# A change to a kernel

A Trainium2 kernel in raw Bass. Each change is traced through the code before it is run; then its result is given, and at the end why.

## The inputs

From the reference program:

~~~python
D_MODEL = 1024
BATCH = 1
SEQ = 256
DEPTH = 2
HEAD_DIM = 64
H_GDN = (3 * D_MODEL) // (8 * HEAD_DIM)
H_MOBA = D_MODEL // (4 * HEAD_DIM)
H_MLSTM = D_MODEL // HEAD_DIM - H_GDN - H_MOBA
W_GDN = H_GDN * HEAD_DIM
W_MOBA = H_MOBA * HEAD_DIM
W_MLSTM = H_MLSTM * HEAD_DIM
MIX_WIDTH = W_GDN + W_MOBA + W_MLSTM
CONV_WIDTH = 4
GDN_CHUNK = 64
MLSTM_CHUNK = 64
MOBA_BLOCK = 256
MOBA_TOPK = 3
MOBA_Q_BLOCK = 128
D_FF = 2816
N_SUB = 3
ALPHA = (2 * DEPTH) ** 0.25
BETA_INIT = (8 * DEPTH) ** -0.25
ADA_INIT = 0.1
LN_EPS = 1e-5
NORM_EPS = 1e-6
IN_SIZES = [3 * W_GDN, H_GDN, H_GDN, W_GDN,
            3 * W_MOBA,
            2 * W_MLSTM, W_MLSTM, H_MLSTM, H_MLSTM, W_MLSTM]
IN_SPLITS = [int(s) for s in np.cumsum(IN_SIZES)[:-1]]
D_IN = int(sum(IN_SIZES))
GRID_W = 64
CTX_LEN = 256
N_MIXERS = 4
Q_BLOCK = 128
ROPE_BASE = 10000.0
EPS = 1e-6
F32 = jnp.float32
MLA_HEADS = 16
MLA_Q_RANK = 384
MLA_KV_RANK = 256
MLA_NOPE = 64
MLA_ROPE = 32
MLA_V = 64
GLA_HEADS = 4
def setup_inputs(seed=0):
    out = dict(first_inputs(seed))
    for name, value in second_inputs(seed + 1).items():
        if name != "x":
            out[name + "_2"] = value
    return out
def setup_inputs(seed=0):
    import zlib
    import numpy as np
    out = dict(_drawn_inputs(seed))
    spreads = {}
    factors = {'ada_b': 3.015,
     'gdn_norm': 8.0,
     'mlstm_i_bias': 8.0,
     'mlstm_norm': 7.971,
     'ada_b_2': 2.808,
     'norm_g_2': 2.798,
     'mla_q_norm_2': 8.0,
     'mla_w_uq_2': 3.043,
     'mla_kv_norm_2': 8.0,
     'gla_b_gf_2': 7.374,
     'gla_b_gb_2': 8.0,
     'gla_o_norm_2': 5.885}
    for name, (base, spread) in spreads.items():
        noise = np.random.default_rng([zlib.crc32(name.encode()), seed]).standard_normal(out[name].shape)
        drawn = base * np.exp(spread * noise) if base else spread * noise
        out[name] = __import__('jax').numpy.asarray(drawn.astype(out[name].dtype))
    for name, factor in factors.items():
        out[name] = (out[name] * factor).astype(out[name].dtype)
    return out
~~~

## The kernel

This version passes the check below. Parts that the changes do not touch are left out, as marked.

~~~python
from contextlib import ExitStack
import numpy as np
import concourse.bass as bass
from concourse import mybir
ALU = mybir.AluOpType
ACT = mybir.ActivationFunctionType
AX = mybir.AxisListType
F32 = mybir.dt.float32
F32R = mybir.dt.float32r
P = 128
T = 256
D = 1024
# ... lines 13 to 24 left out
MLA_H, MLA_DK = 16, 96
# ... lines 26 to 43 left out
COLS = {}
_at = 0
for _name, _n in [("c", 8), ("c2", 16), ("ada_b", 144), ("ada_b2", 48), ("ln_g", 48), ("ln_b", 48),
# ... lines 47 to 54 left out
for _name, _n in [("ident", 128), ("ones", 256), ("blk", 128), ("pairs64", 6 * 64), ("halves", 448),
# ... lines 56 to 64 left out
        self.semaphore, self.found, self.count = semaphore, found, 0
# ... lines 66 to 70 left out
def build(nc, stream, cols_in, tab_in, wg_in, xt_in, ct_in, out, marks):
    found, order = {}, []
    with ExitStack() as ctx:
# ... lines 74 to 92 left out
        mod = sb("mod", [P, 2, 48])
# ... lines 94 to 104 left out
        PS = ctx.enter_context(nc.psum_tensor("ps", [P, 8, 512], F32))
        tensor_done, scalar_done = sem("tensor_done"), sem("scalar_done")
        vector_done, gpsimd_done = sem("vector_done"), sem("gpsimd_done")
# ... lines 108 to 113 left out
        def step(*key):
            return marks[key][1] if marks else 1
# ... lines 116 to 121 left out
        def bank(b, lo=0, hi=512):
            return PS[:, b, lo:hi]
# ... lines 124 to 127 left out
        def table(name, lo=0, n=None):
            a, m = TAB[name]
            return tab[:, a + lo:a + lo + (m - lo if n is None else n)]
        def col(name, i=0, n=1):
            a, _ = COLS[name]
            return cols[:, a + i:a + i + n]
        def tiles(ap, n):
            return ap.rearrange("p (t n) -> p t n", n=n)
        def over(ap, k):
            return ap.unsqueeze(1).to_broadcast([ap.shape[0], k, ap.shape[1]])
        def each(ap, n):
            return ap.unsqueeze(2).to_broadcast([ap.shape[0], ap.shape[1], n])
        wg = table("rope")[0:48, :]
        ident = table("ident")
        ones = table("ones", 0, 128)
        blk = table("blk")
# ... lines 144 to 196 left out
        k_rot, q_rot = table("neg_t"), table("neg_q")
# ... lines 198 to 210 left out
        a_qd = [a_b[d][0] for d in range(2)]
        a_kq = W(1024, 2048)
        a_e = [W(13312 + 2048 * i, 2048) for i in range(2)]
        a_kd, a_kdt = [W(18944 + 1024 * d, 1024) for d in range(2)], [W(20992 + 1024 * d, 1024) for d in range(2)]
        a_o, a_sq = W(13312, 2048), W(15360, 2048)
        a_y = tiles(W(7168, 2048), 256)
        a_rs = tab[:, TAB["neg_t"][0]:TAB["neg_t"][0] + 1024]
        a_end, a_tot = small[:, 40:44], small[:, 44:48]
        def tree_bank(li):
# ... lines 220 to 225 stand in the diff
            return GATE + p // 2 if m in SPLIT_MODS and p % 2 and p < 8 else None
        def is_late(m, ch):
            return m in SPLIT_MODS and ch >= GATE
        def by_rows(m, ch):
            return m == 0 and ch < GATE
# ... lines 231 to 237 stand in the diff
            if is_late(m, ch):
                return tiles(W(7168, 512), 256)
# ... lines 240 to 248 stand in the diff
            if in_slot(m, ch):
                return ring[:, found["chunk_no", "ada", m, ch][1] % RING, 0:256]
            return mod_acc(m, ch)[:, 2 * i]
        def mod_prod(m, ch):
            return ring[:, found["chunk_no", "ada", m, ch][1] % RING, :]
        block = ctx.enter_context(nc.Block())
        @block.tensor
        def _(eng):
            done = Steps(tensor_done, found)
            last = [None]
# ... lines 259 to 264 stand in the diff
                if parity:
                    last[0].then_inc(tensor_done, 1)
                    done.named()
                    eng.wait_ge(tensor_done, done.count)
            def take(*tag):
                held[0] = n = len(order)
                found[("chunk_no",) + tag] = ("", n)
                order.append(tag)
                eng.wait_ge(landed[n % RING], loads(n))
# ... lines 274 to 285 left out
            def leave(*tag):
                found[("chunk_no",) + tag] = ("", len(order))
                order.append(tag)
            def mod_cols(m, ch):
                eng.wait_ge(*step_of("modsum", m, ch))
                n = 1 if m < 6 else 2
                if ch == 0 and m:
                    eng.wait_ge(vector_done, step("mod", m - 1))
                late = 32 if is_late(m, ch) else 0
                for t in range(2):
                    for i in range(n):
                        c = (2 * ch + t) * n + i + late
                        mm(bank(7, c, c + 1), mod_sum(m, ch, i)[:, P * t:P * t + P], ones[:, 0:1], True, True)
                last[0].then_inc(tensor_done, 1)
                done.named("modcol", m, ch)
                if in_slot(m, ch):
                    found["chunk", found["chunk_no", "ada", m, ch][1]] = found["modcol", m, ch]
                if ch == 11:
                    found["modps", m] = found["modcol", m, ch]
            def ffn(l, f):
# ... lines 306 to 312 left out
                for p in range(12):
                    if p < FT // 2:
                        for j in (2 * p, 2 * p + 1):
# ... lines 316 to 341 left out
                            if j % 2 == 0 and late_ada(m, p):
                                leave("ada", m, late_ada(m, p))
                    if p >= 1:
# ... lines 345 to 359 left out
                                for i in range(2):
                                    if t == 0:
                                        eng.wait_ge(vector_done, step("h", m, 2 * p - 2 + i))
                                    down(i, t)
                                if t % 2 and t < KT - 1:
                                    last[0].then_inc(tensor_done, 1)
                                    done.named("accb", m, t // 2)
                        j = 2 * p - 1
# ... lines 368 to 378 stand in the diff
                    eng.wait_ge(scalar_done, step("sqc"))
                    for t in range(KT):
                        mm(bank(6, 0, 256), ones, sq_c[:, t], t == 0, t == KT - 1)
                    last[0].then_inc(tensor_done, 1)
                    done.named("ms2c")
                for t in range(KT):
                    eng.wait_ge(vector_done, step("res", m, t))
# ... lines 386 to 398 stand in the diff
                def head(ap, h, c=None):
                    a = ap[64 * (h % 2):64 * (h % 2) + 64, h // 2, :]
                    return a if c is None else a[:, P * c:P * c + P]
                def half(o, h):
                    return o[64 * (h % 2):64 * (h % 2) + 64, :]
                def project(o, w, ch, t, first=False):
                    for k in range(KT):
                        if first:
# ... lines 407 to 411 left out
                def weights(i, ch):
                    w = tiles(take("win", l, ch), 256)
                    if i in MIXER_ADA:
                        leave("ada", m + 1, MIXER_ADA[i])
                    return w
                held_w = [None, None]
                def part(name):
# ... lines 419 to 423 left out
                    if s in MOD_AT:
                        mod_cols(m + 1, MOD_AT[s])
                    elif s - 2 in MOD_AT and MOD_AT[s - 2] == GATE - 1:
                        eng.wait_ge(vector_done, step("mod", m + 1))
                    if kind == "p":
                        ch, t = [int(x) for x in what.split(".")]
                        if t == 0:
                            held_w[:] = [weights(6 + WIN_LATER.index(ch), ch), held[0]]
# ... lines 432 to 437 left out
                    elif kind == "q":
                        ch, o = int(what), beside(s, 256)
                        w = weights(6 + WIN_LATER.index(ch), ch)
# ... lines 441 to 464 left out
                    elif kind == "lm":
                        p = int(what)
                        for h in (2 * p, 2 * p + 1):
                            mm(half(beside(s, 256), h), each(ident[:, ROW_I + h:ROW_I + h + 1], 64)[:, 0, :], r_nm, True, True, free=True)
                    elif kind == "lb":
                        h = int(what)
                        mm(beside(s, 256), each(ident[:, ROW_I + h:ROW_I + h + 1], 128)[:, 0, :], r_max, True, True)
# ... lines 472 to 477 left out
                    else:
# ... lines 479 to 481 left out
                        for n in range(2):
                            for st in range(2):
                                for h in pair:
                                    o = half(bank(0, 256 * n, 256 * n + 256), h)
                                    lhs = ones[:, 0:64] if n else vt[:, st, 256 + 64 * h:256 + 64 * h + 64]
# ... lines 487 to 498 left out
                for i, ch in enumerate(WIN_FIRST):
# ... lines 500 to 504 left out
                    if i == 2:
                        mod_cols(m + 1, 0)
                    if i == 4:
# ... lines 508 to 514 left out
                        mod_cols(m + 1, 1)
# ... lines 516 to 522 left out
                for t in range(3):
                    mm(banks(4, 1536)[:, 256 * t:256 * t + 256],
                       table("pair", P * t, P)[ROW_B:ROW_B + 32, :], r_beta[ROW_B:ROW_B + 32, :], True, True)
                row_tile(1)
                for t in range(3):
                    mm(banks(4, 1536)[:, 768 + 256 * t:1024 + 256 * t],
                       table("pair", P * t, P)[0:32, :], r_cs[0:32, :], True, True)
# ... lines 530 to 533 left out
                for h in range(6):
                    mm(banks(1, 1536)[:, 256 * h:256 * h + 256], each(ident[0:32, h:h + 1], 128)[:, 0, :], r_cs[0:32, :], True, True)
# ... lines 536 to 617 left out
                def tt(h, c):
                    return g_tt[:, P * (2 * h + c):P * (2 * h + c) + P]
# ... lines 620 to 700 left out
            def mla():
# ... lines 702 to 708 left out
                            eng.wait_ge(scalar_done, step("xx6", k))
                        o = bank(n % 6) if cs == slice(0, 512) else bank(n % 6, cs.start, cs.stop)
                        mm(o, w[:, k, P * (n % 2):P * (n % 2) + P], xa[:, k, cs], k == 0, k == KT - 1)
                def ended(n):
                    if n % 2:
                        release()
                        found["in2", m, n] = found["chunk", held[0]]
                    else:
                        last[0].then_inc(tensor_done, 1)
# ... lines 718 to 724 stand in the diff
                        for k in range(2):
                            at = 256 * (g % 2) + P * i
                            mm(b, w[:, k, at:at + P], cq[:, 3 + k, :], k == 0, k == 1)
                    else:
                        for t in range(2):
                            for k in range(2):
                                at = P * (2 * i - 4 + t)
                                mm(b[:, 256 * t:256 * t + 256], cq[:, 3 + k, at:at + P], w[:, k, 512 + 256 * (g % 2):768 + 256 * (g % 2)], k == 0, k == 1)
                    if g % 2 and i == 3:
# ... lines 734 to 746 left out
                def queries(h):
# ... lines 748 to 751 left out
                    if h:
                        eng.wait_ge(vector_done, step("q_read", h - 1))
# ... lines 754 to 762 left out
                def scores(h):
                    eng.wait_ge(vector_done, step("q_read", h))
# ... lines 765 to 812 left out
                for i in range(2):
                    w = tiles(take("mla_in", i), 256)
                    early.append((w, held[0]))
                    ada(i)
                    for n in (2 * i, 2 * i + 1):
                        unit(n, w, CS)
                    if i == 0:
                        for t in range(KT):
                            eng.wait_ge(*step_of("sqx", t // 4))
# ... lines 822 to 834 stand in the diff
                    if i < 6:
                        ada(i)
                    if i == 5:
                        next_keys(0)
                    for n in (2 * i, 2 * i + 1):
                        if n >= 6:
                            eng.wait_ge(*step_of("in2_read", m, n - 6))
                        unit(n, w, slice(0, 512))
                        held[0] = mine
                        ended(n)
                        if n == 5:
                            for t in range(3):
                                eng.wait_ge(scalar_done, step("cqsq", t))
                                mm(bank(6), ones, tiles(cq_sq, 512)[:, t], t == 0, t == 2)
                            last[0].then_inc(tensor_done, 1)
                            done.named("cqsum", 0)
                        if n == 6:
                            eng.wait_ge(vector_done, step("cqe", 0))
                            for t in range(3, 5):
                                eng.wait_ge(scalar_done, step("cqsq", t))
                                mm(bank(6), ones, tiles(cq_sq, 512)[:, t], t == 3, t == 4)
                            last[0].then_inc(tensor_done, 1)
                            done.named("cqsum", 1)
                        if n >= 10:
                            if n == 10:
                                eng.wait_ge(vector_done, step("cqe", 1))
                                eng.wait_ge(vector_done, step("cqn", m))
                            else:
# ... lines 863 to 869 stand in the diff
                for n in range(8, 14):
                    eng.wait_ge(*step_of("in2_read", m, n))
                eng.wait_ge(vector_done, step("mod", 7))
                eng.wait_ge(scalar_done, step("k_rope"))
                def first_terms(lo, hi):
                    if lo == 0:
                        state["out_no"] = take_both("wout2", 0, 0)
                        eng.wait_ge(vector_done, step("olow", 0))
                        eng.wait_ge(vector_done, step("q_read", MLA_H - 1))
# ... lines 879 to 885 left out
                for h in range(MLA_H + 1):
                    if h < MLA_H:
# ... lines 888 to 892 left out
                    if h + 2 < MLA_H:
# ... lines 894 to 905 left out
                def next_sums(first):
                    for t in (first, first + 1):
                        eng.wait_ge(scalar_done, step("sq7", t))
                        mm(bank(6), ones, tiles(sq2, 512)[:, t], t == 0, t == KT - 1, free=True)
                for ch in range(4):
# ... lines 911 to 916 left out
                    for t in range(2):
# ... lines 918 to 922 left out
                            eng.wait_ge(vector_done, step("res2", m, n - 4))
                        at = slice(P * t, P * t + P)
                        for k in range(KT if n else 0):
                            mm(bank(b), hi[:, k, at], heads_hi(k), k == 0, False, free=True)
                            mm(bank(b), lo[:, k, at], heads_hi(k), False, False, free=True)
                            mm(bank(b), hi[:, k, at], whi_xa[:, k, :], False, k == KT - 1, free=True)
                        if t == 0:
                            last[0].then_inc(tensor_done, 1)
# ... lines 931 to 941 stand in the diff
                def where(u):
                    if u < 10:
                        return u % 6
                    if u < 18:
                        return (u - 10) % 4
                    return {18: 4, 19: 5, 20: 6, 21: 7, 22: 6, 23: 7, 24: 6}[u]
                def freed(u):
                    before = {18: 16, 19: 17, 20: 18, 21: 19, 22: 20, 23: 21, 24: 22}
                    return before.get(u, u - 6 if u < 10 else u - 4)
# ... lines 951 to 1109 left out
                for h in range(4):
                    for dvh in range(2):
                        mm(banks(4, 1024)[:, 256 * h:256 * h + 256], ones, tiles(a_sq, 256)[:, 2 * h + dvh], dvh == 0, dvh == 1)
# ... lines 1113 to 1120 left out
                def last_sums(ch):
                    eng.wait_ge(scalar_done, step("fsq", ch))
                    for t in (2 * ch, 2 * ch + 1):
                        mm(bank(0, 0, 256), ones, tiles(ff_sq, 256)[:, t], t == 0, t == KT - 1, free=True)
# ... lines 1125 to 1151 left out
            for ch in range(GATE):
                w = tiles(take("ada", 0, ch), 256)
# ... lines 1154 to 1160 left out
                if ch:
                    mod_cols(0, ch - 1)
            mod_cols(0, GATE - 1)
# ... lines 1164 to 1173 left out
        def _(eng):
# ... lines 1175 to 1179 left out
            for n, tag in enumerate(order):
# ... lines 1181 to 1186 left out
                if n == GATE - 2:
                    eng.dma_start(res[:, :, XS], xt_in.rearrange("(k p) t -> p k t", p=P)).then_inc(tokens_in, 16)
                if n == GATE + 5:
                    eng.dma_start(tab[:, HEAD:NTAB], tab_in[:, HEAD:NTAB]).then_inc(tables_in, 16)
                if n == wg_after:
                    eng.wait_ge(vector_done, step("q_read", MLA_H - 1))
# ... lines 1193 to 1202 left out
        def _(eng):
# ... lines 1204 to 1231 left out
            def modulate():
# ... lines 1233 to 1235 left out
                highs(m, res[:, :, XS], x[:, 0:8], mod[:, 0, 0:8], range(KT))
# ... lines 1237 to 1239 left out
            def context(half):
                x = tiles(aux[:, 0, 0:32], 2)
                md = tiles(mod[:, 0, :], 2)
# ... lines 1243 to 1246 left out
            def norm(m):
                to_ffn = m < 5 and m % 3
                if m == 5:
# ... lines 1250 to 1252 left out
                    eng.wait_ge(vector_done, step("ms2ce"))
# ... lines 1254 to 1261 left out
                eng.wait_ge(vector_done, step("ve", m))
# ... lines 1263 to 1296 left out
            def mixer(l):
# ... lines 1298 to 1367 left out
                act(rcoef[:, 0:1], col("row_log", l), ACT.Exp, "rco", m).then_inc(scalar_done, 1)
# ... lines 1369 to 1423 left out
            def mla():
# ... lines 1425 to 1431 left out
                md = tiles(mod[:, 0, :], 2)
# ... lines 1433 to 1490 left out
                for h in range(MLA_H + 1):
                    if h:
                        pt_copy(h - 1)
                    if h < MLA_H:
# ... lines 1495 to 1503 left out
            def gla():
# ... lines 1505 to 1511 left out
                md = tiles(mod[:, 1, :], 2)
# ... lines 1513 to 1516 left out
                def biased(d):
                    eng.wait_ge(tensor_done, step("ga", d))
                    for t in range(4):
                        act(a_u[d][:, 512 * t:512 * t + 512], bank(4 + t), ACT.Identity, *(("gu", d) if t == 3 else ()),
                            bias=col("b_g", 4 * d + t)).then_inc(scalar_done, 1)
# ... lines 1522 to 1639 left out
            act(c_cols[:, :, 0], col("c", 0, 8), ACT.Silu).then_inc(scalar_done, 1)
            act(sc[:, 0:8], col("c", 0, 8), ACT.Silu).then_inc(scalar_done, 1)
            eng.wait_ge(scalar_done, done.count)
            act(sc[:, 8:24], col("c2", 0, 16), ACT.Silu, "sc").then_inc(scalar_done, 1)
# ... lines 1644 to 1651 left out
        def _(eng):
# ... lines 1653 to 1657 left out
            def tt(o, a, b, op, *key):
                return do(v.tensor_tensor(o, a, b, op), *key)
            def ts(o, a, s1, op0, s2=None, op1=None, *key):
                return do(v.tensor_scalar(o, a, s1, None, op0) if op1 is None else v.tensor_scalar(o, a, s1, s2, op0, op1), *key)
# ... lines 1662 to 1664 left out
                return do(v.tensor_copy(o, a), *key)
            MUL, ADD, SUB = ALU.mult, ALU.add, ALU.subtract
            def mod_part(m, ch):
                vecs = [i for i in range(1 if m < 6 else 2) if i not in by_gpsimd(m, ch)]
                if not vecs:
                    return
                n = found["chunk_no", "ada", m, ch][1]
                w = tiles(ring[:, n % RING, :], 256)
                acc = mod_acc(m, ch)
# ... lines 1674 to 1680 stand in the diff
                        c = sc[:, k:k + 1] if m < 6 else sc[:, 8 + 2 * k + i:9 + 2 * k + i]
                        a = acc[:, 2 * i + k % 2, :]
                        if k < 2:
                            ts(a, w[:, k, :], c, MUL).then_inc(vector_done, 1)
                        else:
                            eng.wait_ge(vector_done, done.count + 1 - 2 * len(vecs))
                            stt(a, w[:, k, :], c, a, MUL, ADD, *(("modacc", m, ch) if k == KT - 1 and i == vecs[-1] else ())).then_inc(vector_done, 1)
                found["chunk", n] = found["modacc", m, ch]
                pair = acc.rearrange("p (v e) n -> p v e n", e=2)
                eng.wait_ge(vector_done, done.count)
# ... lines 1691 to 1703 stand in the diff
                if m >= 2:
                    eng.wait_ge(scalar_done, step("xm_a", m - 2))
                o = mod[:, m % 2, :]
                x = aux[:, m % 2, :]
                if m in SPLIT_MODS:
                    eng.wait_ge(vector_done, done.count)
                    tt(o[:, 0:16], bank(7, 0, 16), col("ada_b", 24 * m, 16), ADD, "mod", m).then_inc(vector_done, 1)
                    eng.wait_ge(vector_done, done.count)
                    ts(x[:, 0:8], o[:, 8:16], 1.0, ADD, None, None, "aux", m).then_inc(vector_done, 1)
                elif m < 6:
                    eng.wait_ge(vector_done, done.count)
                    tt(o[:, 0:24], bank(7, 0, 24), col("ada_b", 24 * m, 24), ADD, "mod", m).then_inc(vector_done, 1)
                    eng.wait_ge(vector_done, done.count)
                    ts(x[:, 0:8], o[:, 8:16], 1.0, ADD).then_inc(vector_done, 1)
                    if m % 3 == 1:
                        eng.wait_ge(vector_done, done.count)
                        ts(x[:, 8:16], o[:, 16:24], 1.0, ADD, None, None, "aux", m).then_inc(vector_done, 1)
                    else:
                        eng.wait_ge(vector_done, done.count)
# ... lines 1723 to 1729 stand in the diff
                    tt(tiles(x[:, 0:16], 2), tiles(x[:, 0:16], 2), each(col("norm_g", 8 * (m - 6), 8), 2), MUL, "aux", m).then_inc(vector_done, 1)
            def affine(o, i, scale, bias, kts, *key):
                eng.wait_ge(vector_done, done.count)
                for t in kts:
                    ts(o[:, t], i[:, t], scale[:, t:t + 1], MUL, bias[:, t:t + 1], ADD, *(key if t == kts[-1] else ())).then_inc(vector_done, 1)
                    if key:
                        found["xmt", key[1], t] = (vector_done.name, done.count)
            def lows(m, c):
                n = of_ffn(m // 3, (m % 3) // 2, c)
# ... lines 1739 to 1746 left out
            def modulate():
                m, x = 0, aux[:, 0, :]
                affine(xa[:, :, XS], res[:, :, XS], x[:, 0:8], mod[:, 0, 0:8], range(KT), "xm_d", m)
# ... lines 1750 to 1756 left out
            def norm(m):
                g = aux[:, m % 2, 8:16]
                eng.wait_ge(tensor_done, step("accb", m, 0))
                if m in SPLIT_MODS:
                    gate(m)
# ... lines 1762 to 1767 left out
                if m == 5:
                    eng.wait_ge(tensor_done, step("ms2c"))
                    ts(rs2[:, 0:256], bank(6, 0, 256), 1.0 / D, MUL, EPS, ADD, "ms2ce").then_inc(vector_done, 1)
# ... lines 1771 to 1780 left out
                if m < 5:
                    co = aux[:, (m + 1) % 2, :]
                    eng.wait_ge(vector_done, done.count)
                    tt(co[:, 16:24], col("ln_g", 8 * m, 8), co[:, 0:8], MUL).then_inc(vector_done, 1)
                    tt(co[:, 24:32], col("ln_b", 8 * m, 8), co[:, 0:8], MUL).then_inc(vector_done, 1)
                    eng.wait_ge(vector_done, done.count)
                    tt(co[:, 24:32], co[:, 24:32], mod[:, (m + 1) % 2, 0:8], ADD).then_inc(vector_done, 1)
# ... lines 1788 to 1790 left out
                ts(ff_rstd, bank(5, 0, 256), 1.0 / D, MUL, LN_EPS, ADD, "ve", m).then_inc(vector_done, 1)
# ... lines 1792 to 1806 left out
                else:
                    affine(res[:, :, XS], cen, col("ln_g", 40, 8), col("ln_b", 40, 8), range(4, 8))
# ... lines 1809 to 1811 left out
            def ffn(l, f):
# ... lines 1813 to 1815 left out
                for c, (kind, j) in enumerate(FFN_ORDER):
                    if kind == "w13":
                        eng.wait_ge(scalar_done, step("sil", m, j))
                        eng.wait_ge(vector_done, done.count)
                        tt(ff_h, ff_sil[j % 2], bank(4 + j % 3, 256, 512), MUL, "hf", m, j).then_inc(vector_done, 1)
                        if j >= 4:
                            eng.wait_ge(tensor_done, step("down", m, j - 4))
                        eng.wait_ge(vector_done, done.count)
                        copy(hhi[:, j % 4, :], ff_h).then_inc(vector_done, 1)
                        eng.wait_ge(vector_done, done.count)
                        tt(hlo[:, j % 4, :], ff_h, hhi[:, j % 4, :].bitcast(F32), SUB, "h", m, j).then_inc(vector_done, 1)
# ... lines 1827 to 1836 stand in the diff
                at = {"n": 0}
                def conv(t, src, *key):
                    y = qkv[:, t if t < 9 else t - 7]
                    def cw(tap):
                        return col("gconv", 36 * l + 9 * tap + t) if t < 9 else col("mconv", 24 * l + 6 * tap + t - 16)
                    eng.wait_ge(vector_done, done.count)
                    ts(y, src, cw(3), MUL).then_inc(vector_done, 1)
                    for back in (1, 2):
                        eng.wait_ge(vector_done, done.count)
                        stt(y[:, back:], src[:, :T - back], cw(3 - back), y[:, back:], MUL, ADD).then_inc(vector_done, 1)
# ... lines 1847 to 1857 left out
                def part(s):
# ... lines 1859 to 1867 left out
                    elif kind == "ms":
                        h = int(what)
                        eng.wait_ge(tensor_done, step("beside", m, s))
                        stt(m_s[:, h], beside(s), QS, table("neg_q", 0, 384), MUL, ADD, *key).then_inc(vector_done, 1)
# ... lines 1872 to 1874 left out
                    elif kind == "lb":
# ... lines 1876 to 1878 left out
                        tt(l_w[:, h, 0:256], table("neg_t", 0, 256), o, SUB).then_inc(vector_done, 1)
                        tt(l_w[:, h, 256:384], table("neg_t", 256 + P, P), o[:, P:T], SUB, *key).then_inc(vector_done, 1)
# ... lines 1881 to 1901 left out
                def fill(n):
                    for s in range(at["n"], at["n"] + n):
# ... lines 1904 to 1906 left out
                        if s - 1 in MOD_AT and MOD_AT[s - 1] == GATE - 1:
# ... lines 1908 to 1910 left out
                def rows():
# ... lines 1912 to 1917 left out
                    onesrow = table("ones")
# ... lines 1919 to 1921 left out
                    ts(rkeep, r_cs[:, P - 1:P], col("row_keep"), MUL).then_inc(vector_done, 1)
# ... lines 1923 to 1942 left out
                for i, ch in enumerate(WIN_FIRST):
# ... lines 1944 to 1946 left out
                    if ch == 12:
                        ts(r_u, bank(1, 256, 512), col("row_bias", l), ADD, col("row_sign"), MUL, "proj_read", m, i).then_inc(vector_done, 1)
# ... lines 1949 to 1971 left out
                tt(tiles(g_dt, 128), tiles(banks(1, 1536), 128), over(table("neg_t", 0, 128), 12), ADD, "gb_read", m).then_inc(vector_done, 1)
# ... lines 1973 to 1984 left out
                for g in range(2):
                    sl = slice(384 * g, 384 * g + 384)
                    eng.wait_ge(vector_done, done.count)
                    tt(tiles(g_tp[:, sl], 64), tiles(g_ap[:, sl], 64), over(table("halves", 0, 64), 6), MUL).then_inc(vector_done, 1)
                    eng.wait_ge(vector_done, done.count)
                    tt(tiles(g_tp[:, sl], 64), over(table("halves", 384, 64), 6), tiles(g_tp[:, sl], 64), SUB, "t0", m, g).then_inc(vector_done, 1)
# ... lines 1991 to 1994 left out
                for li in range(1, 6):
                    mask = table("halves", 64 * li, 64)
# ... lines 1997 to 2037 left out
                stt(xa[:, 0:3, CS], tiles(o_rstd, 256), col("gdn_norm", l), zg, MUL, MUL, "oa_done", m).then_inc(vector_done, 1)
# ... lines 2039 to 2045 left out
                for t in range(3):
                    stt(xa[:, 5 + t, CS], tiles(l_h, 256)[:, t], col("ml_norm", 3 * l + t), tiles(l_rstd, 256)[:, t], MUL, MUL,
                        *(("mixed", m) if t == 2 else ())).then_inc(vector_done, 1)
                norm(m)
            def mla():
                m = 6
                rope = table("rope")
                x3 = tiles(xn2, 512)
                eng.wait_ge(tensor_done, step("ms2", m))
                ts(rs2[:, 256:512], bank(6, 256, 512), 1.0 / D, MUL, EPS, ADD, "ms2e", m).then_inc(vector_done, 1)
# ... lines 2056 to 2081 stand in the diff
                    if h > 1:
                        eng.wait_ge(tensor_done, step("s2", h - 2))
                    q = q_h[h % 2]
                    eng.wait_ge(vector_done, done.count)
                    tt(q[0:96, :], PS[0:96, 0, :], rope[0:96, :], MUL).then_inc(vector_done, 1)
                    tt(q_rot[64:96, :], PS[96:128, 0, :], rope[96:128, :], MUL).then_inc(vector_done, 1)
                    eng.wait_ge(vector_done, done.count)
                    tt(q[64:96, :], q[64:96, :], q_rot[64:96, :], ADD, "q_read", h).then_inc(vector_done, 1)
                def maxima(h):
# ... lines 2091 to 2118 left out
                def out_low(ch):
                    n = found["chunk_no", "wout2", 0, ch][1]
                    eng.wait_ge(scalar_done, step("oround", ch))
                    tt(low[:, n % RING, :], ring[:, n % RING, :], low[:, (n + 1) % RING, :].bitcast(F32), SUB, "olow", ch).then_inc(vector_done, 1)
                q_part(0)
                q_part(1)
                for h in range(MLA_H + 1):
                    if h < MLA_H:
# ... lines 2127 to 2129 left out
                    if 12 <= h < 15:
                        out_low(h - 12)
                    if h < MLA_H:
                        normalise(h)
                    if h + 2 < MLA_H:
                        q_part(h + 2)
                    if h < 12:
                        kv_copy(h // 4 + 1, h % 4)
                    if h and h % 2 == 0:
                        out_part(h // 2 - 1)
# ... lines 2140 to 2147 stand in the diff
                            stt(res[:, t, cs], PS[:, (2 + t % 4) if t else 0, cs], mod[:, 0, 32 + 2 * t + s:33 + 2 * t + s], res[:, t, cs], MUL, ADD,
                                *(("res2", m, t) if s == 0 else ())).then_inc(vector_done, 1)
            def gla():
                m = 7
                eng.wait_ge(tensor_done, step("ms2", m))
                eng.wait_ge(vector_done, done.count)
                ts(rs2[:, 0:512], bank(6), 1.0 / D, MUL, EPS, ADD, "ms2e", m).then_inc(vector_done, 1)
                eng.wait_ge(scalar_done, step("rs2", m))
                eng.wait_ge(tensor_done, step("y2", 6, 7))
                eng.wait_ge(vector_done, done.count)
                x3 = tiles(xn2, 512)
                x = tiles(aux[:, 1, 0:32], 2)
                md = tiles(mod[:, 1, :], 2)
                for t in range(KT + 1):
                    if t < KT:
                        tt(x3[:, t], res[:, t, :], rs2[:, 0:512], MUL, "xn7", t).then_inc(vector_done, 1)
# ... lines 2164 to 2169 stand in the diff
                    eng.wait_ge(scalar_done, step("gu", d))
                    stt(a_ab[d], a_u[d], -1.0, a_u[d], MUL, ALU.max, "gab", d).then_inc(vector_done, 1)
                ones1 = table("ones")
                def sums(d, s):
                    for h in range(4):
                        do(v.tensor_tensor_scan(a_b[d][s][:, h], ones1, a_u[d][:, 512 * h + 256 * s:512 * h + 256 * s + 256], 0.0, MUL, ADD)).then_inc(vector_done, 1)
                def backward(s):
                    eng.wait_ge(vector_done, done.count)
                    tt(a_b[1][s], a_b[1][s], tiles(a_u[1], 512)[:, :, 256 * s:256 * s + 256], SUB, *(() if s else ("cum",))).then_inc(vector_done, 1)
                for d in range(2):
                    eng.wait_ge(scalar_done, step("gln", d))
# ... lines 2181 to 2205 left out
                def gather(li):
# ... lines 2207 to 2209 left out
                    if li < 0:
                        stt(tiles(a_c, 64), tiles(b, 64), 2.0, over(table("halves", 384, 64), 8), MUL, MUL, "lev_read", li).then_inc(vector_done, 1)
                    elif li < 6:
                        tt(tiles(a_cm, 64), tiles(b, 64), over(table("pairs64", 64 * li, 64), 8), MUL, "lev_read", li).then_inc(vector_done, 1)
# ... lines 2214 to 2261 left out
                for h in range(6):
                    if h < 4:
                        tt(o4[:, h], tiles(banks(0, 2048)[:, 512 * h:512 * h + 512], 256), over(tiles(a_rs, 256)[:, h], 2), MUL, "aon", h).then_inc(vector_done, 1)
                    if 0 < h < 5:
                        eng.wait_ge(vector_done, step("aon", h - 1))
                        for dvh in range(2):
                            k = 2 * h - 2 + dvh
                            eng.wait_ge(*(step_of("in2_read", m, 17 + k) if k else step_of("gate0")))
                            stt(a_y[:, k, :], o4[:, h - 1, dvh], col("o_norm", dvh), a_gate[:, k], MUL, MUL, "aod", k).then_inc(vector_done, 1)
# ... lines 2271 to 2275 left out
                for ch in range(4):
                    eng.wait_ge(tensor_done, step("y2", m, ch))
                    for t in (2 * ch, 2 * ch + 1):
                        stt(tiles(ff_res, 256)[:, t], bank(4 + ch, 256 * (t % 2), 256 * (t % 2) + 256), mod[:, 1, 32 + 2 * t:33 + 2 * t],
# ... lines 2280 to 2285 left out
                for t in range(KT):
                    stt(tiles(ff_cen, 256)[:, t], tiles(ff_res, 256)[:, t], col("final_g", t), ff_rstd, MUL, MUL,
# ... lines 2288 to 2290 left out
            for ch in range(GATE):
                eng.wait_ge(tensor_done, step("modrow", 0, ch))
                if ch >= 2:
                    eng.wait_ge(tensor_done, step("modcol", 0, ch - 2))
# ... lines 2295 to 2305 left out
        def _(eng):
            done = Steps(gpsimd_done, found)
            def mod_chunk(m, ch):
                n = found["chunk_no", "ada", m, ch][1]
# ... lines 2310 to 2315 left out
                nc.gpsimd.tensor_tensor(tiles(prod, 256), tiles(prod, 256), each(sc[:, 0:8], 256), ALU.mult).then_inc(gpsimd_done, 1)
# ... lines 2317 to 2321 left out
            for m in (2, 5):
                for ch in range(GATE):
                    mod_chunk(m, ch)
    return found, order
def constant_tables():
# ... lines 2327 to 2332 left out
    put("ones", np.ones((P, 256)))
# ... lines 2334 to 2336 left out
    both = [first[:, li] + first[:, li].T for li in range(6)]
# ... lines 2338 to 2356 left out
def parameter_columns(a):
    c = np.zeros((P, NCOLS), np.float32)
    def put(name, x, lo=0):
        at, _ = COLS[name]
# ... lines 2361 to 2367 left out
    put("ada_b2", by_tile(a["ada_b_2"]))
# ... lines 2369 to 2393 left out
def chunk_of(tag, a):
    kind = tag[0]
    if kind == "ada":
        m, ch = tag[1:]
# ... lines 2398 to 2406 left out
        l, ch = tag[1:]
# ... lines 2408 to 2445 left out
def kernel(**inputs):
# ... lines 2447 to 2455 left out
    _, (marks, order) = program(1, None)
    order = [tag for tag in order if tag != ("rounded",)]
    nc, _ = program(len(order), marks)
# ... lines 2459 to 2469 left out
~~~

## The check

Each version is built for the chip and then run in the instruction-level simulator with its race detector on. The run must end, and the outputs must be finite and agree with the reference within bounds. A version can fail by a data race, a semaphore race, a deadlock, NaN or inf, wrong values, a read of memory that it has not written, or a refusal by the build. The simulator fills memory that was never written with NaN and refuses most reads of bytes that still belong to an earlier tile. The race detector takes semaphore waits and drains, with what follows from them, as order. Queue order serves between TensorE's matmuls and transposes, except in the row-tile case below; on another engine it does not order a compute instruction's write after an earlier compute instruction's read, whatever the distance. It also counts as data races, when nothing orders them, two engines on one PSUM bank and 32-partition quadrant, reads included; two matmuls from different row tiles of one tiling mode into one bank and quadrant; and two Pool instructions in which different Q7 cores both read or both write the same 16 partitions, the cores being counted from each operand's start partition. A wait on an engine's compute instruction covers its earlier compute instructions. Most reads of SBUF or PSUM bytes last written under another tensor's name are refused, padding included.

## Change 1, to the kernel above

~~~diff
--- before.py
+++ after.py
@@ -220,6 +220,11 @@
             return 7 if li % 2 == 0 else 6
         GATE, SPLIT_MODS = 8, (0, 2, 5)
         MIXER_ADA = {0: 0, 1: 1, 3: 2, 4: 3, 6: 4, 8: 5, 10: 6, 11: 7}
+        LATE_MODS = [(6, ch) for ch in range(GATE, 12)] + [(7, ch) for ch in range(GATE)]
+        def ada_of(m, p):
+            if m != 5:
+                return p
+            return p - 2 if 2 <= p < GATE + 2 else None
         def beside(s, n=384):
             return bank(0, 0, n) if s % 2 == 0 else bank(7, 128, 128 + n)
         def late_ada(m, p):
@@ -231,7 +236,7 @@
         def by_gpsimd(m, ch):
             return [0] if m in (2, 5) and ch < GATE else []
         def mod_acc(m, ch):
-            if m == 7:
+            if m == 7 or m == 6 and ch >= GATE:
                 return tiles(W(12800 + 1024 * (ch % 4), 1024), 256)
             if m == 6:
                 return tiles(W(6144, 1024), 256)
@@ -240,9 +245,14 @@
             return tiles(W(6144 + 512 * (ch % 2), 512), 256)
         def mod_before(m, ch):
             if is_late(m, ch):
-                return ch - 1 if ch > GATE else None
-            back = {6: 1, 7: 4}.get(m, 2)
-            return ch - back if ch >= back else None
+                return (m, ch - 1) if ch > GATE else None
+            if (m, ch) in LATE_MODS:
+                i = LATE_MODS.index((m, ch))
+                return LATE_MODS[i - 4] if i >= 4 else None
+            if m == 7:
+                return None
+            back = {6: 1}.get(m, 2)
+            return (m, ch - back) if ch >= back else None
         def in_slot(m, ch):
             return m in (2, 5) and ch < GATE
         def mod_sum(m, ch, i):
@@ -259,6 +269,9 @@
             held = [None]
             def mm(o, l, r, start, stop, free=False):
                 last[0] = nc.tensor.matmul(o, l, r, start=start, stop=stop, skip_group_check=free)
+            def keep_clock(b, n):
+                for _ in range(n):
+                    nc.tensor.matmul(bank(b, 0, 256), ones, table("ones"), start=True, stop=True)
             def turn(o, i, k=128):
                 last[0] = nc.tensor.transpose(o, i, ident[0:k, 0:k])
             def row_tile(parity):
@@ -368,11 +381,12 @@
                         release()
                         c += 1
                         found["down", m, j] = found["down", m, j - 1] = found["chunk", held[0]]
-                    leave("ada", m + 1, p)
+                    if ada_of(m, p) is not None:
+                        leave("ada", m + 1, ada_of(m, p))
                     if p and late_ada(m, p - 1):
                         mod_cols(m, late_ada(m, p - 1))
-                    if p:
-                        mod_cols(m + 1, p - 1)
+                    if p and ada_of(m, p - 1) is not None:
+                        mod_cols(m + 1, ada_of(m, p - 1))
                 found["acc", m] = found["accb", m, 3] = found["down", m, FT - 1]
             def norm_sums(m):
                 if m == 5:
@@ -386,13 +400,18 @@
                     mm(bank(4, 0, 256), ones, tiles(ff_res, 256)[:, t], t == 0, t == KT - 1)
                 last[0].then_inc(tensor_done, 1)
                 done.named("mu", m)
-                if m % 3 != 1:
+                if m == 5:
+                    eng.wait_ge(vector_done, step("ms2ce"))
+                    keep_clock(6, 5)
+                if m % 3 != 1 and m != 5:
                     mod_cols(m + 1, 11)
                 for t in range(KT):
                     eng.wait_ge(scalar_done, step("sq", m, t // 2))
                     mm(bank(5, 0, 256), ones, tiles(ff_sq, 256)[:, t], t == 0, t == KT - 1)
                 last[0].then_inc(tensor_done, 1)
                 done.named("var", m)
+                if m < 5:
+                    keep_clock(6, 5)
             def mixer(l):
                 m = 3 * l + 1
                 at = {"n": 0, "slot": 0}
@@ -718,7 +737,7 @@
                         done.named("in2", m, n)
                 def ada(i):
                     for c in (2 * i, 2 * i + 1):
-                        leave("ada", 7, c)
+                        leave("ada", *LATE_MODS[c])
                 def keys_values(g, i):
                     w, b = state["ukv"], bank(6)
                     if i < 2:
@@ -822,13 +841,15 @@
                             mm(bank(6, 256, 512), ones, sq_x[:, t], t == 0, t == KT - 1)
                         last[0].then_inc(tensor_done, 1)
                         done.named("ms2", m)
+                        eng.wait_ge(vector_done, step("ve", 5))
+                        keep_clock(5, 4)
                 for i in range(2):
                     w, held[0] = early[i]
                     for n in (2 * i, 2 * i + 1):
                         unit(n, w, XS)
                         ended(n)
                 for c in (0, 1):
-                    mod_cols(7, c)
+                    mod_cols(*LATE_MODS[c])
                 for i in range(2, 7):
                     w = tiles(take("mla_in", i), 256)
                     mine = held[0]
@@ -863,7 +884,7 @@
                                 kv_read(0, n - 11)
                             keys_values(0, n - 10)
                     for c in (2 * i - 2, 2 * i - 1):
-                        mod_cols(7, c)
+                        mod_cols(*LATE_MODS[c])
                 eng.wait_ge(*step_of("in2_read", m, 12))
                 queries(0)
                 queries(1)
@@ -931,11 +952,16 @@
                             done.named("y2", m, n)
                     release()
                     found["y2", m, 2 * ch + 1] = found["chunk", held[0]]
+                    leave("ada", 7, GATE + ch)
                     if ch:
                         next_sums(2 * ch - 2)
+                        mod_cols(7, GATE + ch - 1)
+                mod_cols(7, 11)
                 next_sums(6)
                 last[0].then_inc(tensor_done, 1)
                 done.named("ms2", 7)
+                eng.wait_ge(vector_done, step("q_read", MLA_H - 1))
+                keep_clock(0, 7)
             def gla():
                 m = 7
                 at = {"u": 0}
@@ -1674,7 +1700,7 @@
                 if m == 0 and ch == 0:
                     eng.wait_ge(scalar_done, step("sc"))
                 if mod_before(m, ch) is not None:
-                    eng.wait_ge(tensor_done, step("modcol", m, mod_before(m, ch)))
+                    eng.wait_ge(tensor_done, step("modcol", *mod_before(m, ch)))
                 eng.wait_ge(landed[n % RING], loads(n))
                 for k in range(KT):
                     for i in vecs:
@@ -1691,13 +1717,17 @@
                 tt(pair[:, :, 0, :], pair[:, :, 0, :], pair[:, :, 1, :], ADD, "modsum", m, ch).then_inc(vector_done, 1)
             def gate(m):
                 eng.wait_ge(tensor_done, step("modps", m))
-                eng.wait_ge(tensor_done, step("modcol", m + 1, 10))
+                eng.wait_ge(tensor_done, step("modcol", m + 1, 10 if m < 5 else GATE - 1))
                 eng.wait_ge(vector_done, done.count)
                 tt(mod[:, m % 2, 16:24], bank(7, 48, 56), col("ada_b", 24 * m + 16, 8), ADD, "gate", m).then_inc(vector_done, 1)
                 eng.wait_ge(vector_done, done.count)
                 ts(aux[:, m % 2, 8:16], mod[:, m % 2, 16:24], 1.0, ADD, 0.5, MUL).then_inc(vector_done, 1)
+            def late_gate(m):
+                eng.wait_ge(tensor_done, step("modcol", 7, GATE - 1 if m == 6 else 11))
+                eng.wait_ge(vector_done, done.count)
+                tt(tiles(mod[:, m % 2, 32:48], 2), tiles(bank(7, 32, 48), 2), each(col("ada_b2", 24 * (m - 6) + 16, 8), 2), ADD, "gate", m).then_inc(vector_done, 1)
             def modulation(m):
-                if m in SPLIT_MODS:
+                if m in SPLIT_MODS or m >= 6:
                     eng.wait_ge(tensor_done, step("modcol", m, GATE - 1))
                 else:
                     eng.wait_ge(tensor_done, step("modps", m))
@@ -1723,7 +1753,7 @@
                         ts(x[:, 8:16], o[:, 16:24], 1.0, ADD, 0.5, MUL, "aux", m).then_inc(vector_done, 1)
                 else:
                     eng.wait_ge(vector_done, done.count)
-                    tt(tiles(o, 2), tiles(bank(7, 0, 48), 2), each(col("ada_b2", 24 * (m - 6), 24), 2), ADD, "mod", m).then_inc(vector_done, 1)
+                    tt(tiles(o[:, 0:32], 2), tiles(bank(7, 0, 32), 2), each(col("ada_b2", 24 * (m - 6), 16), 2), ADD, "mod", m).then_inc(vector_done, 1)
                     eng.wait_ge(vector_done, done.count)
                     ts(x[:, 0:16], o[:, 16:32], 1.0, ADD).then_inc(vector_done, 1)
                     eng.wait_ge(vector_done, done.count)
@@ -1827,10 +1857,12 @@
                     if c + 3 < len(FFN_ORDER):
                         lows(m, c + 3)
                     if kind == "w13" and j % 2:
-                        mod_part(m + 1, j // 2)
+                        if ada_of(m, j // 2) is not None:
+                            mod_part(m + 1, ada_of(m, j // 2))
                     elif kind == "w13" and late_ada(m, j // 2):
                         mod_part(m, late_ada(m, j // 2))
-                mod_part(m + 1, 11)
+                if ada_of(m, 11) is not None:
+                    mod_part(m + 1, 11)
                 norm(m)
             def mixer(l):
                 m = 3 * l + 1
@@ -2056,26 +2088,27 @@
                 eng.wait_ge(scalar_done, step("rs2", m))
                 for t in range(KT):
                     tt(x3[:, t, XS], res[:, t, XS], rs2[:, 256:512], MUL, "xn6", t).then_inc(vector_done, 1)
-                for ch in range(5):
-                    mod_part(7, ch)
+                for c in range(5):
+                    mod_part(*LATE_MODS[c])
                 eng.wait_ge(tensor_done, step("in2", m, 5))
                 eng.wait_ge(vector_done, done.count)
                 tt(k_rot[64:96, :], PS[64:96, 5, :], rope[64:96, :], MUL).then_inc(vector_done, 1)
                 tt(q_rot[64:96, :], PS[96:128, 5, :], rope[96:128, :], MUL, "in2_read", m, 5).then_inc(vector_done, 1)
                 eng.wait_ge(vector_done, done.count)
                 tt(k_rot[64:96, :], k_rot[64:96, :], q_rot[64:96, :], ADD, "kr").then_inc(vector_done, 1)
-                mod_part(7, 5)
-                for i, ch in ((0, 6), (1, 7)):
+                mod_part(*LATE_MODS[5])
+                for i, c in ((0, 6), (1, 7)):
                     eng.wait_ge(tensor_done, step("cqsum", i))
                     eng.wait_ge(scalar_done, step("xx6", 7))
                     ts(rs2[:, 512 * i:512 * i + 512], bank(6), 1.0 / (384, 256)[i], MUL, EPS, ADD, "cqe", i).then_inc(vector_done, 1)
-                    mod_part(7, ch)
+                    mod_part(*LATE_MODS[c])
                 eng.wait_ge(scalar_done, step("cqr", m))
                 for t in range(5):
                     g = col("q_norm", t) if t < 3 else col("kv_norm", t - 3)
                     stt(cq[:, t], cq[:, t], g, rs2[:, 0:512] if t < 3 else rs2[:, 512:1024], MUL, MUL, *(("cqn", m) if t == 4 else ())).then_inc(vector_done, 1)
-                for ch in range(8, 12):
-                    mod_part(7, ch)
+                for c in range(8, 12):
+                    mod_part(*LATE_MODS[c])
+                late_gate(6)
                 modulation(7)
                 def q_part(h):
                     eng.wait_ge(tensor_done, step("q2", h))
@@ -2140,8 +2173,10 @@
                     if h > 2 and h % 2:
                         heads_low((h - 3) // 2)
                 heads_low(7)
-                out_low(3)
                 for ch in range(4):
+                    mod_part(7, GATE + ch)
+                    if ch == 1:
+                        out_low(3)
                     for t in (2 * ch, 2 * ch + 1):
                         eng.wait_ge(tensor_done, step("y2", m, t))
                         for s, cs in ((1, CS), (0, XS)):
@@ -2164,6 +2199,7 @@
                     if t:
                         eng.wait_ge(vector_done, step("xn7", t - 1))
                         ts(xa[:, t - 1, XS], x3[:, t - 1, XS], x[:, t - 1, 0:1], MUL, md[:, t - 1, 0:1], ADD, "xd", t - 1).then_inc(vector_done, 1)
+                late_gate(7)
                 eng.wait_ge(tensor_done, step("in2", m, 0))
                 copy(a_r, bank(0), "in2_read", m, 0).then_inc(vector_done, 1)
                 for d in range(2):
~~~

### Trace

1. Hunks, in order.
 - Definitions: `LATE_MODS` holds 12 entries, (6,8..11) then (7,0..7). `ada_of(5,p)` gives p-2 for p=2..9.
 - `mod_acc`: m=6 with ch>=8 moves to `W(12800 + 1024*(ch%4))`. `mod_before` now returns pairs.
 - `keep_clock`: dummy matmuls into columns 0:256 of a bank.
 - Tensor `ffn`: `leave` and `mod_cols` go through `ada_of`.
 - `norm_sums`: dummies in bank 6, and (6,11) is dropped there.
 - Tensor `mla`: the ada chunks come from `LATE_MODS`, with dummies in bank 5.
 - Tensor output loop: `leave("ada", 7, GATE + ch)`, `mod_cols(7, 8..11)`, and dummies in bank 0.
 - Vector: `mod_part` wait, `gate`, new `late_gate`, and `modulation` on columns 0:32.
 - Vector `ffn`, then `mla`: remapped chunks; `out_low(3)` moves into the output loop behind `mod_part(7,9)`.
 - Vector `gla`: `late_gate(7)`.

2. `ada_of` in ffn 5. p=0,1 give None; p=2 gives 0; p=9 gives 7; p=10,11 give None. Tensor issues `mod_cols(6, ada_of(5, p-1))`, so the last is (6,7) at p=10. Vector calls `mod_part(6, ada_of(5, j//2))` at odd j; j=19 gives 7. Every leave has one part and one cols. `gate(5)` waits for modcol (6,7), which precedes the norm. Modcol (5,11) comes from p=7 and is issued at p=8. This closes.

3. Accumulators. (6,0..7) use `W(6144,1024)`, and each waits for the previous modcol. `LATE_MODS` index 4, (7,0), shares 12800 with (6,8) and waits for `LATE_MODS[0]`. Index 11, (7,7), waits for index 7, (7,3). (7,8..11) have no `mod_before`: does (7,8) overwrite what modcol (7,4) reads? `late_gate(6)` waits for `step("modcol", 7, GATE - 1)`, and a wait covers earlier tensor instructions. Closed for these accumulators. Other owners of W 12800..16896 during attention are in omitted lines.

4. Bank 7 columns. For m>=6 the column is (2ch+t)*2+i: ch 0..7 fills 0..31 and ch 8..11 fills 32..47. `modulation` reads 0:32 after modcol (m,7). `late_gate(6)` reads 32:48 after (7,7), which follows (6,11). (7,8) overwrites column 32 only after `modsum` (7,8), which Vector issues after `late_gate(6)`. Attention waits for `step("mod", 7)`, issued after that read. `late_gate(7)` waits for (7,11) and comes before the `a_r` copy, on which the gate product into banks 4..7 depends. Closed.

5. `keep_clock(6, 5)` for m=5 waits for `ms2ce`. Is there a cycle? Tensor has already incremented `ms2c` and `mu`, and Vector emits `ms2ce` after `ms2c`. No cycle appears. `keep_clock(5, 4)` waits for `ve` 5, the reader of bank 5. The m<5 dummies in bank 6 follow the `res` waits, which cover the last FFN reads of that bank through `h`.

6. `keep_clock(0, 7)` waits for q_read 15, yet bank 0 also holds y2 of t=0, which Vector reads for `res2`. Does a dummy race with it? `next_sums(6)` waits for `sq7` 6 and 7, squares of residuals taken after `res2` 6 and 7, and `res2` 0 precedes those. The later wait covers it. Closed.

7. Chunk numbers in the output loop. `take_both` reserves two numbers: `out_low` reads the rounded high part from `low[:, (n + 1) % RING, :]` and puts the low part in slot n%RING, and `kernel` strips the tag `("rounded",)` from `order`. With n for the first output chunk:
 - before: wout2 0..3 at n, n+2, n+4, n+6, each with a partner one above;
 - after: wout2 0 at n, partner n+1, ada (7,8) n+2; wout2 1 at n+3, partner n+4, ada (7,9) n+5; wout2 2 at n+6, partner n+7, ada (7,10) n+8; wout2 3 at n+9.

8. When is each needed? Vector still runs `if 12 <= h < 15: out_low(h - 12)`. So `out_low(2)` at h=14 needs `oround` 2, hence chunk n+6 landed and slot (n+7)%RING free. Before, three chunks used n..n+5, exactly six slots, with `out_low(3)` outside the head loop. Now they reach n+7, eight slots.

9. Who frees wout2 0? The tensor `release()` in the output loop, after its products with the heads. Those need all heads, `heads_low(7)` included, which Vector issues after h=16. If RING is 6, chunk n+6 reuses slot n and its load waits for that release; if RING is 7, partner n+7 reuses slot n. Either way Vector at h=14 waits for `oround` 2, which waits for a release that waits for Vector's heads 14 and 15. That is a cycle. With RING of 8 or more there is none.

10. RING is in an omitted line. A bound from space, per partition: a ring slot is 2048 fp32 = 8192 B. W reaches 20992+1024+1024 = 23040 words = 92160 B. `res` and `xa` are 8x512 words, 16384 B each, making 124928 B. Tables visible: ident 128, ones 256, blk 128, pairs64 384, halves 448, pair 384, neg_t 512, neg_q 512, rope 512, so at least 3264 words = 13056 B, making 137984 B. Eight slots add 65536, making 203520 B. The Trainium skill's SBUF page leaves about 208 KiB = 212992 B. The rest is about 9,400 B for `cols` (over 312 words shown), `hhi` and `hlo` (4x256 words each, 8192 B together if outside W), `rs2` (4096 B if outside W), `small`, `mod` and `aux`. RING of 8 does not fit if these stand alone; 6 fits, and matches the old count of six. Placement inside W is unseen, so the bound is strong but not complete.

11. The moved `out_low(3)`: n+9 needs n+3 freed (RING 6), which is tensor ch=1. That needs `out_low(1)` and `heads_low(7)`, already issued by Vector. This placement is free of a cycle; `out_low(2)` was left at its old place.

12. Remaining: `late_gate` operands are [P,8,2] from PSUM with one SBUF broadcast, legal on VectorE. `mod[:, 0, 32:48]` is written before `res2` reads it, with waits between.

13. Weighing: the accumulators, banks 0, 5, 6 and 7, and the gate columns close. The ada chunks placed between the output weights stretch what `out_low(2)` needs from six slots to eight before anything can be released. With a ring of six or seven this stops on every schedule. The forecast is a deadlock, with the unseen RING as the main doubt.

Verdict before the run: it deadlocks (chance of passing: 40 in 100).

### Result

The version passed the check. It also gave the right result on a Trainium2 chip.

## Why change 1 passed

A near version failed with a data race:

~~~text
PsumBankConflict: PSUM bank conflict (core 0): PE WRITE(ps) and the earlier DVE READ(ps) both use PSUM bank 7, partitions 0-31, and nothing orders them: the earlier instruction is DVE instruction #2134 and engine PE is only synchronized with DVE instructions through #2133.
Prior Instruction I-18380 : DVE TensorTensor wait:S[vector_done]>=2133 out=[dt.float32@mod_set+80:[[96, 128], [1, 16]]] in=[dt.float32@ps_set+3616:[[4096, 128], [1, 16]], dt.float32@cols_set+208:[[485, 128], [1, 8], [0, 2]]] op=AluOpType.add  update:S[vector_done]++1
[cut]
~~~

From that version to this one:

~~~diff
--- before.py
+++ after.py
@@ -2200,7 +2200,7 @@
                         eng.wait_ge(vector_done, step("xn7", t - 1))
                         ts(xa[:, t - 1, XS], x3[:, t - 1, XS], x[:, t - 1, 0:1], MUL, md[:, t - 1, 0:1], ADD, "xd", t - 1).then_inc(vector_done, 1)
+                late_gate(7)
                 eng.wait_ge(tensor_done, step("in2", m, 0))
                 copy(a_r, bank(0), "in2_read", m, 0).then_inc(vector_done, 1)
-                late_gate(7)
                 for d in range(2):
                     eng.wait_ge(scalar_done, step("gu", d))
~~~

The place that could most easily break is bank 7 at the hand-over from the last ada chunks to gla. `late_gate` reads `bank(7, 32, 48)`, while TensorE later writes banks 4 to 7 for the products that `biased` reads as `bank(4 + t)`. The passing code puts `late_gate(7)` before `copy(a_r, bank(0), "in2_read", m, 0)`. A TensorE wait on that copy therefore covers the gate read too, since a wait on an engine's compute instruction covers its earlier compute instructions.

The near version had the call after the copy. Its message names DVE #2134 reading `ps_set+3616`, which is 7 * 512 + 32, and writing `mod_set+80`, which is 48 + 32: exactly `late_gate(7)`. That instruction itself waits for 2133, and TensorE is synchronized through #2133, so #2133 is likely the `a_r` copy. The TensorE write is likely the first gla product in bank 7; the message does not name its line. Order is missing by one increment, and moving one line supplies it.

The rule comes from the message and the check: two engines on one PSUM bank and 32-partition quadrant need order. The Trainium skill's PSUM page says the same pairing raises `PSUM_COLLISION`. In the other direction, `late_gate` waits for modcol (7,11), the last of the ada column sums.

The trace in hindsight. Steps 10 and 13 went wrong. Step 8 counts the need for slots n to n+7 correctly, and step 9 says rightly that its cycle holds only for a ring of six or seven. Step 10 favours six because it "matches the old count of six", and its space sum reaches 203520 B for eight slots, leaving about 9,400 B. The sum excludes eight only if enough of the remaining buffers, such as `hhi` and `hlo`, lie outside W, which step 10 itself called unseen.

The printed move pointed the other way. `if ch == 1: out_low(3)` stands after `mod_part(7, GATE + ch)`. With eight slots, wout2 3 and its partner reuse n+1 and n+2, and n+2 holds ada (7,8), which Vector must consume first; so the move is just what eight slots require, and `out_low(2)` at h=14 fits exactly. That ring size is an inference, but the pass rules out step 9's cycle. Step 13 then rested its forecast of a deadlock on a size never established. Step 4 had named the decisive placement of `late_gate(7)` and closed it rightly.

To carry over. When a new PSUM read is added on VectorE, check that it stands before the VectorE instruction whose count TensorE waits for before it rewrites that bank. When chunks are inserted into a ring, treat a deadlock that depends on an unestablished ring size as conditional, and test that size against where the change moved the consumers.
